# A change to a kernel

A Trainium2 kernel in raw Bass. Each change is traced through the code before it is run; then its result is given, and at the end why.

## The inputs

From the reference program:

~~~python
D_MODEL = 1024
BATCH = 1
SEQ = 512
DEPTH = 2
MEM_LEN = 256
D_FF = 2816
CONV_CH = 256
CONV_W = 31
SC_CH = 256
SC_W = 3
N_HEADS = 8
HEAD_DIM = 64
ATT_W = N_HEADS * HEAD_DIM
IDX_HEADS = 4
IDX_DIM = 64
TOPK_MAX = 256
Q_BLOCK = 128
ROPE_THETA = 10000.0
XA_HEADS = 4
XA_DIM = D_MODEL // XA_HEADS
MIX_W = CONV_CH + SC_CH + ATT_W
SPLIT_SIZES = (CONV_CH, CONV_CH,
               SC_CH, SC_CH, SC_CH,
               ATT_W, ATT_W, ATT_W,
               IDX_HEADS * IDX_DIM, IDX_DIM, IDX_HEADS)
N_IN = sum(SPLIT_SIZES)
SPLIT_POINTS = tuple(int(v) for v in np.cumsum(SPLIT_SIZES)[:-1])
IDX_SCALE = (IDX_HEADS ** -0.5) * (IDX_DIM ** -0.5)
RET_HEADS = 4
RET_QK_DIM = 64
RET_V_DIM = 128
RET_CHUNK = 128
DIFF_HEADS = 4
DIFF_HEAD_DIM = 64
DIFF_V_DIM = 2 * DIFF_HEAD_DIM
FFN_HIDDEN = ((int(math.ceil(8 * D_MODEL / 3)) + 255) // 256) * 256
NORM_EPS = 1e-6
RET_Q_W = RET_HEADS * RET_QK_DIM
RET_V_W = RET_HEADS * RET_V_DIM
DIFF_V_W = DIFF_HEADS * DIFF_V_DIM
def setup_inputs(seed=0):
    out = dict(first_inputs(seed))
    for name, value in second_inputs(seed + 1).items():
        if name != "x":
            out[name + "_2"] = value
    return out
def setup_inputs(seed=0):
    import zlib
    import numpy as np
    out = dict(_drawn_inputs(seed))
    spreads = {}
    factors = {'ffn1_norm': 3.291,
     'conf_ln_g': 4.903,
     'conf_ln_b': 4.841,
     'xa_norm': 8.0,
     'mem_norm': 8.0,
     'ffn2_norm': 5.337,
     'final_norm': 3.314,
     'ret_norm_2': 17.005,
     'diff_norm_2': 12.894,
     'ffn_norm_2': 2.979,
     'final_norm_2': 8.119}
    for name, (base, spread) in spreads.items():
        noise = np.random.default_rng([zlib.crc32(name.encode()), seed]).standard_normal(out[name].shape)
        drawn = base * np.exp(spread * noise) if base else spread * noise
        out[name] = __import__('jax').numpy.asarray(drawn.astype(out[name].dtype))
    for name, factor in factors.items():
        out[name] = (out[name] * factor).astype(out[name].dtype)
    return out
~~~

## The kernel

This version passes the check below. Parts that the changes do not touch are left out, as marked.

~~~python
import math
from contextlib import ExitStack, contextmanager
import numpy as np
import concourse.bass as bass
from concourse import mybir
F32 = mybir.dt.float32
F32R = mybir.dt.float32r
I32 = mybir.dt.int32
ACT = mybir.ActivationFunctionType
ALU = mybir.AluOpType
AX_X = mybir.AxisListType.X
P = 128
S = 512
D = 1024
F = 2816
KT = D // P
NQ = S // P
MEM = 256
RING = 4
CH = KT * P
BIG = 1e30
TAKEN = -3e38
EPS = 1e-6
LN_EPS = 1e-5
TAPS, SC_TAPS = 31, 3
TOPK = 128
ROUNDS = TOPK // 8
PAD, SC_PAD = TAPS - 1, SC_TAPS - 1
MADE, ADDED = 2 * TAPS, 2 * TAPS - 2
LOG_GAMMA = [math.log(1.0 - 2.0 ** (-5 - h)) for h in range(4)]
SLOPE = [2.0 ** (-8.0 * (h + 1) / 4) for h in range(4)]
LAM_INIT = [0.8 - 0.6 * math.exp(-0.3 * m) for m in range(2)]
TWO_PI = (6.28125, 0.0019350051879882812, 2 * math.pi - 6.28125 - 0.0019350051879882812)
ROUND = 1.5 * 2 ** 23
C_ID, C_ONE, C_ROT, C_DIST, C_NEG, C_DEC, C_BIG, C_INV = 0, 128, 256, 384, 896, 1408, 1920, 2048
C_N = C_INV + 1
G_FFN1, G_FINAL, G_MIX, G_XA, G_MEM, G_FFN2, G_ATTN2, G_FINAL2, G_FFNN2 = 0, 16, 24, 40, 56, 72, 88, 104, 112
G_DW, G_DWB = 128, 252
G_JOINT = 280
G_LNG, G_LNB, G_SC, G_RET, G_DIF = 256, 260, 264, 276, 278
G_N = 3 * P
IN1 = ([(3072, 68), (2816, 128), (2944, 128)]
       + [(128 * c, 128) for c in range(10)]
       + [(1280 + 128 * c, 128) for c in range(12)])
N_IN1 = len(IN1)
C_AV, C_AG, C_BG, C_CG, C_BH, C_Q, C_K, C_V = 3, 5, 7, 9, 11, 13, 17, 21
R_Q, R_K, R_V, R_G, D_Q, D_K, D_V = 0, 2, 4, 8, 12, 16, 20
NORM0 = R_G + 9
F_GROUPS = [(0, 8), (8, 8), (16, 6)]
F_TILES = F // P
N_FFN = 2 * F_TILES + KT * len(F_GROUPS)
O_MIX = N_FFN
O_OUT = O_MIX + len(IN1)
O_WQ = O_OUT + 8
O_KV = O_WQ + 8
O_WO = O_KV + 16
O_FFN2 = O_WO + 8
N_L1 = O_FFN2 + N_FFN
O2_OUT = 24
O2_FFN = O2_OUT + 8
N_L2 = O2_FFN + N_FFN
L1_AT = [0, N_L1]
L2_AT = [2 * N_L1, 2 * N_L1 + N_L2]
LAG = 3
ROPES, SCORES1, PV1 = 11, 48, 12
TAP_STEPS = range(7, 24)
def taps_at(c):
    n = len(TAP_STEPS)
    return range((c - TAP_STEPS[0]) * MADE // n, (c - TAP_STEPS[0] + 1) * MADE // n) if c in TAP_STEPS else range(0)
def rounds_before(p):
    return min(3 * ROUNDS, 3 * (p - 5) if p < 13 else 24 + 9 * (p - 13) // 4 if p < 21 else 42 + 2 * (p - 21))
WTILES = [0, 128, 384, 768]
def constants():
    c = np.zeros((P, C_N), np.float32)
    p = np.arange(P)[:, None]
    m = np.arange(S)[None, :]
    c[:, C_ID:C_ID + P] = np.eye(P)
    for j in range(P):
        c[j + 32 if j % 64 < 32 else j - 32, C_ROT + j] = -1.0 if j % 64 < 32 else 1.0
    dist = 384 + p - m
    c[:, C_DIST:C_DIST + S] = dist
    c[:, C_NEG:C_NEG + S] = np.where(dist >= 0, 0.0, -BIG)
    c[:, C_DEC:C_DEC + S] = np.where(m - p >= 0, m - p, 1e9)
    c[:, C_BIG:C_BIG + P] = np.where(np.arange(P)[None, :] <= p, 0.0, BIG)
    inv = (10000.0 ** (-np.arange(0, 64, 2) / 64)).astype(np.float32)
    c[:, C_INV] = inv[np.arange(P) % 32]
    c[:, C_ONE:C_ONE + P] = 1.0
    return c
class At:
    def __init__(self, base, i=0):
        self.base, self.i = base, i
        self.slot, self.no, self.turn = base % RING, base + 4 * i, base // RING + i
    def plus(self, c):
        return At(self.base + c, self.i)
class Chain:
    def __init__(self, sem):
        self.sem, self.base, self.k = sem, 0, 0
    def done(self, eng, ins):
        ins.then_inc(self.sem, 1)
        self.k += 1
        eng.wait_ge(self.sem, self.base + self.k)
    @contextmanager
    def loop(self, eng, start, end, per):
        base, k = self.base, self.k
        with eng.Fori(start, end) as i:
            self.base = base + (i - start) * per
            yield i
            assert self.k == k + per, f"per should be {self.k - k}"
        self.base, self.k = base, k + per * (end - start)
def two_blocks(nc, A, out):
    ctx = ExitStack()
    with ctx:
        def sb(name, shape, dt=F32):
            return ctx.enter_context(nc.sbuf_tensor(name, shape, dt))
        def sem(name):
            return ctx.enter_context(nc.semaphore(name))
# ... lines 117 to 124 left out
        mem = sb("mem", [P, 16140])
        with ExitStack() as operands:
            u_hi, u_lo, h_hi, h_lo = (
                operands.enter_context(nc.sbuf_tensor(n, [P, KT * S], F32R)) for n in ("u_hi", "u_lo", "h_hi", "h_lo"))
        spare = sb("spare", [P, 4 * KT * S])
        U_HI, U_LO, H_HI = 0, KT, 2 * KT
        bank = [ctx.enter_context(nc.psum_tensor(f"bank{i}", [P, S], F32)) for i in range(8)]
        def from_slot(n):
            return [bank[(n + i) % RING] for i in range(RING)] + bank[RING:]
        def view(at, n):
            return mem[:, at:at + n]
        def tile(t, k, n=1):
            if isinstance(k, int):
                return t[:, k * S:(k + n) * S]
            return t[:, bass.ds(k * S, n * S)]
        def col(k):
            return par[:, k:k + 1] if isinstance(k, int) else par[:, bass.ds(k, 1)]
        def f32(ap):
            return ap.bitcast(F32)
        ident, rot = const[:, C_ID:C_ID + P], const[:, C_ROT:C_ROT + P]
        ones = const[:, C_ONE:C_ONE + P]
        one = const[:, C_ONE:C_ONE + 1]
        y_buf = [view(13572, S), view(14084, S)]
        square, diag = y_buf
        rope_t = view(14596, S)
        sumsq = rope_t
        conv = [view(15108, S), view(15620, S)]
        gate_t, tanh_t, up_t = view(0, S), view(S, S), view(2 * S, S)
        sp = [tile(spare, U_HI + i) for i in range(4)]
        prob = [tile(spare, U_HI + 4 + i) for i in range(4)]
        px = [p_[:, 0:MEM] for p_ in prob]
        dsp = [[tile(spare, U_HI + 2 * b + i) for i in range(2)] for b in range(4)]
        dp = [[tile(spare, U_LO + 2 * b + i) for i in range(2)] for b in range(4)]
        q_t, k_t, v_t = view(0, 2048), view(2048, 2048), view(4096, 2048)
        work = [view(6144 + WTILES[t], P * (t + 1)) for t in range(NQ)]
        pt = [view(11520, 2048), view(7424, 2048)]
        q_idx = [view(7424 + S * h, S) for h in range(2)]
        a_pad = [view(9472 + (PAD + S) * i, PAD + S) for i in range(2)]
        k_idx = view(10556, S)
        yb_t = k_idx
        tap_t = [tile(spare, H_HI + 6 + i) for i in (0, 1, KT, KT + 1)]
        relu_t = [view(11520 + S * i, S) for i in range(2)]
        c_pad = [view(11520 + (SC_PAD + S) * i, SC_PAD + S) for i in range(2)]
        b_gate = [view(12548 + S * i, S) for i in range(2)]
        qx = view(0, 4096)
        km, vm = view(4096, 2048), view(6144, 2048)
        mem_in = view(8192, 2048)
        ptx = [view(10240 + 1024 * i, 1024) for i in range(2)]
        vx_t = [view(12800 + MEM * i, MEM) for i in range(2)]
        rq_t, rk_t, rv_t = view(0, 1024), view(1024, 1024), view(2048, 2048)
        dq_t, dk_t, dv_t = view(11264, 2048), view(2048, 2048), view(0, 2048)
        head_d = rope_t
        z_t = view(4096, 2048)
        table = [view(6144 + S * i, S) for i in range(2)]
        sd = view(7168, 2048)
        d_pt = [sd, view(9216, 2048)]
        gate_s = view(9216, 2048)
        zsq = conv
        x_in = view(0, 4096)
        par_in = view(8192, G_N)
        pos_i = view(9216, S).bitcast(I32)
        ang, turns, cos_half, x_sq = view(9728, S), view(10752, S), view(11264, S), view(11776, NQ * D)
        lam_in = view(10240, 2 * 4 * 64)
        y_out = tile(spare, U_HI, KT)
        z_in = view(2048, 4096)
        j_sq, j_sum = view(2048, 4096), view(6144, S)
        j_diag, j_scale = y_buf[0], view(11264, S)
        neg_max = [small[:, i:i + 1] for i in range(8)]
        row_sum = [small[:, 8 + i:9 + i] for i in range(8)]
        row_inv = [small[:, 16 + i:17 + i] for i in range(8)]
        var, inv = small[:, 24:28], small[:, 28:32]
        ln_var, ln_inv = small[:, 32:36], small[:, 36:40]
        w_idx = small[:, 40:56]
        max8 = small[:, 56:64]
        h_var, h_inv = small[:, 64:80], small[:, 80:96]
        minus_half = small[:, 96:112]
        neg_lam = small[:, 112:114]
        lam_s = small[:, 114:118]
# ... lines 203 to 205 left out
        D_BANK = ((4, 5), (0, 1))
        V_BANK = (7, 4)
        R_BANK = (6, 5)
        S_BANK, T_BANK = (4, 5, 3), (6, 7)
# ... lines 210 to 228 left out
        wi_tr, wi_set = sem("wi_tr"), sem("wi_set")
        idx_mm, idx_relu, idx_add = sem("idx_mm"), sem("idx_relu"), sem("idx_add")
        pads, a_tanh, a_glu = sem("pads"), sem("a_tanh"), sem("a_glu")
        tap_made, tap_added = sem("tap_made"), sem("tap_added")
# ... lines 233 to 245 left out
        chain_v, chain_a, chain_p = sem("chain_v"), sem("chain_a"), sem("chain_p")
        W = {n: A[n].rearrange("l (k p) n -> l p k n", p=P) for n in (
# ... lines 248 to 252 left out
            def load(p, w, l, k0, kn, c, width=P):
                sp_e.wait_ge(split, p.no + 1)
                dst = raw[:, p.slot, 0:kn * P].rearrange("p (k n) -> p k n", n=P)[:, :, 0:width]
                cols = slice(c, c + width) if isinstance(c, int) else bass.ds(c, width)
                sp_e.dma_start(dst, w[l, :, k0:k0 + kn, cols]).then_inc(raw_in[p.slot], 16)
            def load_ffn(n, l, gate, up, down, ahead=0):
                for f0, fn in F_GROUPS:
                    with sp_e.Fori(0 if f0 else ahead, fn // 2) as i:
                        for j in range(4):
                            load(At(n + j, i), W[up if j % 2 else gate], l, 0, KT, (i * 2 + (f0 + j // 2)) * P)
                    n = n + 2 * fn
                    with sp_e.Fori(0, 2) as i:
                        for j in range(4):
                            load(At(n + j, i), W[down], l, f0, fn, (i * 4 + j) * P)
                    n = n + 8
            def load_plain(n, l, name, chunks):
                with sp_e.Fori(0, chunks // 4) as i:
                    for j in range(4):
                        load(At(n + j, i), W[name], l, 0, KT, (i * 4 + j) * P)
# ... lines 272 to 322 left out
        def _(pe):
            mm = nc.tensor.matmul
            def chunk(p, rhs_hi, rhs_lo, kn=KT, last=None, n=S, ks=None):
# ... lines 326 to 330 left out
                for k in ks:
                    if last is not None and k >= kn - 2:
                        pe.wait_ge(last[0], last[1] - (kn - 1 - k))
                    w = slice(k * P, (k + 1) * P)
# ... lines 335 to 341 left out
            def stat(q):
                pe.wait_ge(sq_sum, 8 * q)
                for t in range(NQ):
                    ins = mm(bank[7][:, t:t + 1], sumsq[:, t * P:(t + 1) * P], one, start=True, stop=True)
                if q == 8:
                    for t in range(NQ):
                        ins = mm(bank[7][:, NQ + t:NQ + t + 1], j_sum[:, t * P:(t + 1) * P], one, start=True, stop=True)
                ins.then_inc(stat_mm, 1)
            def spread(q):
                pe.wait_ge(stat_diag, q + 1)
                mm(bank[7][:, :], ones, diag, start=True, stop=True).then_inc(stat_bc, 1)
            def first_two(p, q, j, **kw):
                last = (u_ready, 8 * q + 8)
                if j == 0:
                    pe.wait_ge(u_ready, 8 * q + 6)
                chunk(p, u_hi, u_lo, last=last if j == 0 else None)
                if j == (1 if q == 8 else 0) and q:
                    stat(q)
                if j == 1 and q and q != 8:
                    spread(q)
            def result_transpose(k):
                pe.wait_ge(z_rounded, k + 1)
                if k >= 2:
                    pe.wait_ge(x_set, 16 + k - 1)
                for t in range(NQ):
                    ins = nc.tensor.transpose(bank[4 + k % 2][:, t * P:(t + 1) * P], z_in[:, k * S + t * P:k * S + (t + 1) * P], ident)
                ins.then_inc(x_tr, 1)
            def ffn(n, q, f, end=False):
                for g, (f0, fn) in enumerate(F_GROUPS):
                    if g == 0:
                        if not q:
                            for k in range(KT):
                                pe.wait_ge(u_ready, k + 1)
                                chunk(At(n), u_hi, u_lo, ks=range(k, k + 1))
                        for j in range(0 if q else 1, 4):
                            first_two(At(n + j), q, j)
                            if not q and j == 1:
                                pe.wait_ge(par_in_set, 16 * 15)
                                for t in range(3):
                                    ins = nc.tensor.transpose(bank[6][:, t * P:(t + 1) * P], par_in[:, t * P:(t + 1) * P], ident)
                                ins.then_inc(par_tr, 1)
                            if not q and j == 2:
                                spread(0)
                    with pe.Fori(1 if g == 0 else 0, fn // 2) as i:
# ... lines 386 to 402 left out
            def plain(at, chunks, hi, lo, n=S, last=None):
                if last is not None:
                    pe.wait_ge(last[0], last[1] - 2)
                    for j in range(4):
                        chunk(At(at + j), hi, lo, n=n, last=last if j == 0 else None)
                with pe.Fori(0 if last is None else 1, chunks // 4) as i:
                    for j in range(4):
                        chunk(At(at + j, i), hi, lo, n=n)
            def rotate(r0, r, n, src, rows=P):
                pe.wait_ge(taken, n + RING + 1)
                if r >= 2:
                    pe.wait_ge(roped, r0 + r - 1)
                mm(bank[R_BANK[r % 2]][0:rows, :], rot[0:rows, 0:rows], src[0:rows, :], start=True, stop=True).then_inc(rot_mm, 1)
            def transposes(e, src, blocks, to, width=P):
                for j in range(blocks):
                    ins = nc.tensor.transpose(bank[to][:, j * P:(j + 1) * P], src[:, j * P:(j + 1) * P], ident)
                ins.then_inc(e, 1)
            def v_transpose(v0, i, n, c, blocks=NQ, src=None, banks=T_BANK):
                pe.wait_ge(taken, n + RING + 1)
                if i >= 2:
                    pe.wait_ge(v_set, v0 + i - 1)
                transposes(v_tr, src if src is not None else y_buf[c % 2], blocks, banks[c % 2])
            pe.wait_ge(first_in, 32)
            nc.tensor.transpose(bank[3][:, 0:2 * KT], par_in[0:2 * KT, 0:P], const[0:2 * KT, C_ID:C_ID + 2 * KT]).then_inc(par_tr, 1)
            for t in range(NQ):
                pe.wait_ge(x_landed[t], 16)
            for k in range(KT):
                if k >= 4:
                    pe.wait_ge(x_set, k - 3)
                for t in range(NQ):
                    ins = nc.tensor.transpose(bank[4 + k % 4][:, t * P:(t + 1) * P],
                                              x_in[:, t * D + k * P:t * D + (k + 1) * P], ident)
                ins.then_inc(x_tr, 1)
            for l in range(2):
                L = L1_AT[l]
                turned = from_slot(L + O_OUT)
                ffn(L, 4 * l, 2 * l)
                n0, q, r0 = L + O_MIX, 4 * l + 1, ROPES * l
                for c in range(N_IN1):
                    if c < 2:
                        first_two(At(n0 + c), q, c)
                    else:
                        chunk(At(n0 + c), u_hi, u_lo)
                    p = c - 1
                    if p == 0:
                        rotate(r0, 0, n0, y_buf[0], 64)
                        for t in range(NQ):
                            ins = nc.tensor.transpose(bank[7][:, 4 * t:4 * t + 4], y_buf[0][64:68, t * P:(t + 1) * P],
                                                      const[64:68, C_ID + 64:C_ID + 68])
                        ins.then_inc(wi_tr, 1)
                    if 1 <= p < 3:
                        rotate(r0, p, n0 + p, y_buf[p % 2])
                    if C_Q <= p < C_V:
                        rotate(r0, 3 + p - C_Q, n0 + p, y_buf[p % 2])
                    if p == 4:
                        pe.wait_ge(roped, r0 + 3)
                        pe.wait_ge(k_low, 16 * (l + 1))
                        for i in range(12):
                            t, h = 1 + i // 4, i % 4
                            rows = slice(64 * (h % 2), 64 * (h % 2) + 64)
                            if i >= 2:
                                pe.wait_ge(idx_relu, 12 * l + i - 1)
                            mm(bank[S_BANK[i % 2]][:, 0:P * (t + 1)], q_idx[h // 2][rows, t * P:(t + 1) * P],
                               k_idx[rows, 0:P * (t + 1)], start=True, stop=True).then_inc(idx_mm, 1)
                    if p >= C_V:
                        v_transpose(12 * l, p - C_V, n0 + p, p, banks=V_BANK)
                v_transpose(12 * l, 3, n0 + N_IN1 - 1, N_IN1 - 1, banks=V_BANK)
                s0, pv0 = SCORES1 * l, PV1 * l
                pe.wait_ge(roped, r0 + ROPES)
                pe.wait_ge(taken, n0 + N_IN1 + RING)
                pe.wait_ge(v_set, 12 * l + 4)
                def pv_sparse(h):
                    pe.wait_ge(t_set, s0 + 4 * h + 4)
                    if h >= 4 and h % 2 == 0:
                        pe.wait_ge(o_ready, PV1 * l + h // 2 - 1)
                    o = turned[(h // 2) % 2]
                    rows = slice(64 * (h % 2), 64 * (h % 2) + 64)
                    for j in range(NQ):
                        ins = mm(o[rows, j * P:S], v_t[:, j * S + 64 * h:j * S + 64 * h + 64],
                                 pt[h % 2][:, j * S + j * P:(j + 1) * S], start=j == 0, stop=j == NQ - 1)
                    ins.then_inc(pv_mm, 1)
                for i in range(32 + LAG + 2):
                    if i < 32:
                        h, t = i // 4, i % 4
                        rows = slice(64 * (h % 2), 64 * (h % 2) + 64)
                        if i >= 3:
                            pe.wait_ge(s_min, s0 + i - 2)
                        mm(turned[S_BANK[i % 3]][:, 0:P * (t + 1)],
                           q_t[rows, (h // 2) * S + t * P:(h // 2) * S + (t + 1) * P],
                           k_t[rows, (h // 2) * S:(h // 2) * S + P * (t + 1)], start=True, stop=True).then_inc(s_mm, 1)
                    n = i - LAG
                    if 0 <= n < 32:
                        pe.wait_ge(p_norm, s0 + n + 1)
                        if n >= 2:
# ... lines 497 to 569 left out
            for l in range(2):
                L = L2_AT[l]
# ... lines 572 to 574 left out
                def r_scores(h, j):
                    i = 4 * h + j
                    rows = slice(64 * (h % 2), 64 * (h % 2) + 64)
                    if i >= 2:
                        pe.wait_ge(r_dec, 16 * l + i - 1)
                    mm(bank[S_BANK[i % 2]][:, 0:S - j * P], rk_t[rows, (h // 2) * S + j * P:(h // 2) * S + (j + 1) * P],
                       rq_t[rows, (h // 2) * S + j * P:(h // 2 + 1) * S], start=True, stop=True).then_inc(r_mm, 1)
                def r_values(h, j):
                    pe.wait_ge(r_dec, 16 * l + 4 * h + j + 1)
                    if j == 0 and h >= 1:
                        pe.wait_ge(z_sq, e0 + h)
                    ins = mm(bank[6][:, j * P:S], rv_t[:, j * S + h * P:j * S + (h + 1) * P],
                             sd[:, j * S:(j + 1) * S - j * P], start=j == 0, stop=j == NQ - 1)
                    if j == NQ - 1:
                        ins.then_inc(rpv_mm, 1)
                def head_stat(h, first, to):
                    pe.wait_ge(z_sq, e0 + first + h + 1)
                    if first and h:
                        pe.wait_ge(z_norm, e0 + first + h)
                    for t in range(NQ):
                        ins = mm(turned[to][:, 4 * h + t:4 * h + t + 1], zsq[h % 2][:, t * P:(t + 1) * P], one,
                                 start=True, stop=True)
                    ins.then_inc(z_mm, 1)
                def head_spread(h, first, banks):
                    pe.wait_ge(h_d, e0 + first + h + 1)
                    if h >= 2 and not first:
                        pe.wait_ge(z_norm, e0 + first + h - 1)
                    mm(turned[banks[h % 2]][:, :], ones, head_d, start=True, stop=True).then_inc(h_bc, 1)
# ... lines 603 to 693 left out
        def _(act):
            a = nc.scalar.activation
            chain = Chain(chain_a)
            def round_weights(p, ahead=RING):
                act.wait_ge(raw_in[p.slot], (p.turn + (1 + ahead // 4)) * 16)
                if ahead:
                    act.wait_ge(tiles, p.no + 1)
                a(w_hi[:, p.slot, :], raw[:, p.slot, :], ACT.Copy).then_inc(rounded, 1)
            def finish(q, k, gain):
                a(tile(u_hi, k), tile(x, k), ACT.Copy, scale=col(gain)).then_inc(u_rounded, 1)
            def keep_rstd(q):
                act.wait_ge(stat_bc, q + 1)
                a(rstd[:, :], bank[7][:, :], ACT.Copy).then_inc(rstd_set, 1)
            def step(p, more=True):
                if more:
                    round_weights(p)
            def ffn(n, q, f, gain, more=True, joint=False):
                for g, (f0, fn) in enumerate(F_GROUPS):
                    def pair(p, f_at, h_at):
                        step(p)
                        act.wait_ge(taken, p.no + RING + 1)
                        a(tanh_t, gate_t, ACT.Tanh, scale=0.5).then_inc(f_tanh, 1)
                        step(p.plus(1))
                        act.wait_ge(f_prod, F_TILES * f + f_at + 1)
                        a(tile(h_hi, h_at), gate_t, ACT.Copy).then_inc(f_rounded, 1)
# ... lines 719 to 733 left out
                    def down(p, k, more):
                        step(p, more)
                        if end:
                            act.wait_ge(taken, p.no + RING + 1)
                            finish(q + 1, k, gain + k)
                        if end and joint:
                            a(tile(j_sq, k), tile(x, k), ACT.Square, scale=col(G_FINAL + k)).then_inc(j_squared, 1)
                    if end and not more:
                        for k in range(KT):
                            step(At(n + k), k < 4)
# ... lines 744 to 750 left out
            def plain_finish(n, q, gain):
                with act.Fori(0, 2) as i:
                    for j in range(4):
                        step(At(n + j, i))
                        act.wait_ge(taken, At(n + j, i).no + RING + 1)
                        finish(q, i * 4 + j, i * 4 + (gain + j))
            def v_store(i, c, dst, blocks=NQ, banks=T_BANK):
                act.wait_ge(v_tr, i + 1)
                a(dst, bank[banks[c % 2]][:, 0:blocks * P].rearrange("p (j n) -> p j n", n=P), ACT.Copy)\
                    .then_inc(v_set, 1)
            for k in range(KT):
                act.wait_ge(x_tr, k + 1)
                a(tile(x, k), bank[4 + k % 4][:, :], ACT.Copy).then_inc(x_set, 1)
                if k == 0:
                    act.wait_ge(par_set, 1)
                act.wait_ge(x_set, k + 1)
                finish(0, k, G_FFN1 + k)
                if k % 2:
                    round_weights(At(k // 2), 0)
            for t in range(NQ):
                act.wait_ge(x_landed[t], 16)
                a(x_sq[:, t * D:(t + 1) * D], x_in[:, t * D:(t + 1) * D], ACT.Square, accum_out=var[:, t:t + 1]).then_inc(x_squared, 1)
            act.wait_ge(tab_set, 1)
            act.wait_ge(pool_set, 3)
            a(sin_t[:, :], cos_t[:, :], ACT.Sin, scale=0.5)
            a(cos_half, cos_t[:, :], ACT.Sin, scale=0.5, bias=half_pi).then_inc(tab_sin, 1)
            act.wait_ge(par_set, 2)
            a(lam_s, lam_s, ACT.Exp).then_inc(tab_sin, 1)
            keep_rstd(0)
            act.wait_ge(par_set, 3)
            for l in range(2):
                L = L1_AT[l]
                turned = from_slot(L + O_OUT)
                ffn(L, 4 * l, 2 * l, G_MIX + 8 * l)
                n0, q, r0 = L + O_MIX, 4 * l + 1, ROPES * l
                for c in range(N_IN1):
                    step(At(n0 + c))
                    if c == 1:
                        keep_rstd(q)
                    p = c - 1
                    if p == 4:
                        for i in range(12):
                            act.wait_ge(idx_mm, 12 * l + i + 1)
                            if i >= 2:
                                act.wait_ge(idx_add, 12 * l + i - 1)
                            n = P * (i // 4 + 2)
                            a(relu_t[i % 2][:, 0:n], bank[S_BANK[i % 2]][:, 0:n], ACT.Relu).then_inc(idx_relu, 1)
                    if c in (C_AG, C_AG + 1):
                        act.wait_ge(taken, n0 + c + RING + 1)
                        a(y_buf[c % 2], y_buf[c % 2], ACT.Tanh, scale=0.5).then_inc(a_tanh, 1)
                    for n in taps_at(c):
                        i, j = n % 2, n // 2
                        if n < 2:
                            act.wait_ge(a_glu, 4 * l + i + 1)
                        if n >= 6:
                            act.wait_ge(tap_added, ADDED * l + n - 5)
                        w, src = col(G_DW + 2 * (TAPS * l + j) + i), a_pad[i][:, j:j + S]
                        if j == 0:
                            ins = a(conv[i], src, ACT.Identity, scale=w, bias=col(G_DWB + 2 * l + i))
                        else:
                            ins = a(tap_t[n % 4], src, ACT.Copy, scale=w)
                        ins.then_inc(tap_made, 1)
                    if c in (C_BH + 3, C_BH + 5):
                        i = (c - C_BH - 3) // 2
                        act.wait_ge(y_made, 2 * l + i + 1)
                        a(tile(h_hi, 2 + i), yb_t, ACT.Copy).then_inc(y_rounded, 1)
                    if p >= C_V:
                        i = p - C_V
                        v_store(12 * l + i, p, v_t.rearrange("p (j n) -> p j n", j=NQ)[:, :, i * P:(i + 1) * P], banks=V_BANK)
                v_store(12 * l + 3, N_IN1 - 1, v_t.rearrange("p (j n) -> p j n", j=NQ)[:, :, 3 * P:4 * P], banks=V_BANK)
                s0 = SCORES1 * l
                for i in range(32 + LAG + 3):
                    n = i - LAG
                    if 0 <= n < 32:
                        h, t = n // 4, n % 4
                        act.wait_ge(t_mm, s0 + n + 1)
                        if h >= 2 and t == 0:
                            act.wait_ge(pv_mm, PV1 * l + h - 1)
# ... lines 829 to 902 left out
            for l in range(2):
                L = L2_AT[l]
                turned = from_slot(L + O2_OUT)
                q, v0, e0 = 8 + 2 * l, 24 + 8 * l, 8 * l
                def decay(h):
                    if h >= 2:
                        act.wait_ge(r_dec, 16 * l + 4 * (h - 2) + 4)
                    a(table[h % 2], const[:, C_DEC:C_DEC + S], ACT.Exp, scale=LOG_GAMMA[h]).then_inc(dec_set, 1)
                def head_square(h, first, done, to):
                    act.wait_ge(done, (4 * l if done is rpv_mm else 2 * PV1 + 4 * l) + h + 1)
                    if h >= 2:
                        act.wait_ge(z_mm, e0 + first + h - 1)
                    a(tile(z_t, h), turned[to][:, :], ACT.Copy)
                    a(zsq[h % 2], turned[to][:, :], ACT.Square).then_inc(z_sq, 1)
                def head_round(h, first):
                    act.wait_ge(z_norm, e0 + first + h + 1)
                    a(tile(h_hi, first + h), tile(z_t, h), ACT.Copy).then_inc(o_rounded, 1)
# ... lines 920 to 980 left out
        def _(v):
            tt, ts, stt = nc.vector.tensor_tensor, nc.vector.tensor_scalar, nc.vector.scalar_tensor_tensor
            chain = Chain(chain_v)
            def rest_of_weights(p, ahead=RING):
                v.wait_ge(rounded, p.no + ahead + 1)
                tt(w_lo[:, p.slot, :], raw[:, p.slot, :], f32(w_hi[:, p.slot, :]), ALU.subtract).then_inc(split, 1)
            def rest(dst_hi, dst_lo, src, scale, e):
                stt(dst_lo, src, scale, f32(dst_hi), ALU.mult, ALU.subtract).then_inc(e, 1)
            def scaled(dst, p, factor=1.0, rows=P):
                v.wait_ge(tiles, p.no + 1)
                stt(dst[0:rows, :], bank[p.slot][0:rows, :], factor, rstd[0:rows, :], ALU.mult, ALU.mult).then_inc(taken, 1)
            def make_diag(values, to, e):
                for t in range(NQ):
                    ins = ts(to[:, t * P:(t + 1) * P], ident, values[:, t:t + 1], None, ALU.mult)
                ins.then_inc(e, 1)
# ... lines 996 to 1010 left out
            def finish(q, k, gain):
                v.wait_ge(u_rounded, k + 8 * q + 1)
                rest(tile(u_hi, k), tile(u_lo, k), tile(x, k), col(gain), u_ready)
            def residual(p, k, factor):
                v.wait_ge(tiles, p.no + 1)
                stt(tile(x, k), bank[p.slot][:, :], factor, tile(x, k), ALU.mult, ALU.add).then_inc(taken, 1)
            def result(k):
                v.wait_ge(x_tr, 8 + k + 1)
                nc.vector.tensor_copy(y_out.rearrange("p (t d) -> p t d", t=NQ)[:, :, k * P:(k + 1) * P],
                                      bank[4 + k % 2][:, :].rearrange("p (t n) -> p t n", n=P)).then_inc(x_set, 1)
            def ffn(n, q, f, gain, factor, more=True):
                for g, (f0, fn) in enumerate(F_GROUPS):
                    def gate(p, f_at):
                        if f_at is not None:
                            v.wait_ge(f_ready, F_TILES * f + (f_at - 1) + 1)
                        v.wait_ge(tiles, p.no + 1)
                        tt(gate_t, bank[p.slot][:, :], rstd[:, :], ALU.mult).then_inc(taken, 1)
                    def up(p, f_at, h_at):
                        v.wait_ge(tiles, p.no + 1)
                        tt(up_t, bank[p.slot][:, :], rstd[:, :], ALU.mult).then_inc(taken, 1)
                        v.wait_ge(f_tanh, F_TILES * f + f_at + 1)
                        chain.done(v, stt(gate_t, tanh_t, 1.0, gate_t, ALU.add, ALU.mult))
                        tt(gate_t, gate_t, up_t, ALU.mult).then_inc(f_prod, 1)
                        rest_of_weights(p)
                        v.wait_ge(f_rounded, F_TILES * f + f_at + 1)
                        rest(tile(h_hi, h_at), tile(h_lo, h_at), gate_t, 1.0, f_ready)
# ... lines 1037 to 1052 left out
                    end = g == len(F_GROUPS) - 1
                    if end and not more:
                        for k in range(KT):
                            residual(At(n + k), k, factor)
# ... lines 1057 to 1070 left out
            def plain_finish(n, q, gain):
                with v.Fori(0, 2) as i:
                    for j in range(4):
                        residual(At(n + j, i), i * 4 + j, 1.0)
                        rest_of_weights(At(n + j, i))
                        finish(q, i * 4 + j, i * 4 + (gain + j))
            def normalise(i, p, s_at):
                v.wait_ge(p_exp, s_at + 1)
                chain.done(v, nc.vector.reciprocal(row_inv[i % 4], row_sum[i % 4]))
                ts(p, p, row_inv[i % 4], None, ALU.mult).then_inc(p_norm, 1)
# ... lines 1081 to 1124 left out
            for l in range(2):
                L = L1_AT[l]
# ... lines 1127 to 1129 left out
                def combine(r, p, dst, rows=P, between=None):
                    v.wait_ge(rot_mm, r0 + r + 1)
                    chain.done(v, tt(rope_t[0:rows, :], bank[R_BANK[r % 2]][0:rows, :], sin_t[0:rows, :], ALU.mult))
                    if between:
                        between()
                    v.wait_ge(cos_mul, r0 + r + 1)
                    tt(dst[0:rows, :], rope_t[0:rows, :], y_buf[p % 2][0:rows, :], ALU.add).then_inc(roped, 1)
                    v.wait_ge(roped, r0 + r + 1)
                def top_rounds(first, last):
                    for n in range(first, min(last, 3 * ROUNDS)):
                        w = work[1 + n // ROUNDS]
                        chain.done(v, nc.vector.max(max8, w))
                        chain.done(v, nc.vector.match_replace(w, max8, w, TAKEN))
                def take(c):
# ... lines 1144 to 1156 left out
                    elif c < C_BH:
                        if c == C_CG:
                            for i in range(2):
                                chain.done(v, nc.vector.memset(c_pad[i][:, 0:SC_PAD], 0.0))
                        scaled(c_pad[c - C_CG][:, SC_PAD:], at)
                    elif c < C_Q:
                        scaled(y_buf[c % 2], at)
                        v.wait_ge(taken, n0 + c + RING + 1)
                        cp = c_pad[c - C_BH][:, SC_PAD:]
                        chain.done(v, tt(cp, cp, y_buf[c % 2], ALU.mult))
                    elif c < C_K:
                        scaled(y_buf[c % 2], at, -0.125)
                    else:
                        if c >= C_V + 2:
                            v.wait_ge(v_tr, 12 * l + c - 2 - C_V + 1)
                        scaled(y_buf[c % 2], at)
                def rounds():
                    top_rounds(rounds_before(p), rounds_before(p + 1))
                for c in range(N_IN1):
                    if c == 0:
                        rest_of_weights(At(n0))
                        norm_scale(q)
                        continue
                    if c == 1:
                        v.wait_ge(rstd_set, q + 1)
                        take(0)
                    take(c)
                    rest_of_weights(At(n0 + c))
                    p = c - 1
                    if p == 0:
                        combine(0, 0, k_idx, 64)
                        v.wait_ge(wi_tr, l + 1)
                        ts(w_idx, bank[7][:, 0:16], 1.0 / 16, None, ALU.mult).then_inc(wi_set, 1)
                    if 1 <= p < 3:
                        combine(p, p, q_idx[p - 1])
                    if p == 4:
                        v.wait_ge(wi_set, l + 1)
                        for i in range(12):
                            t, h = 1 + i // 4, i % 4
                            v.wait_ge(idx_relu, 12 * l + i + 1)
                            if h:
                                v.wait_ge(idx_add, 12 * l + i)
                            n = P * (t + 1)
                            base = work[t] if h else const[:, C_NEG + S - n:C_NEG + S]
                            stt(work[t], relu_t[i % 2][:, 0:n], w_idx[:, 4 * t + h:4 * t + h + 1], base, ALU.mult, ALU.add)\
                                .then_inc(idx_add, 1)
                        v.wait_ge(idx_add, 12 * l + 12)
                    if p in (C_AG, C_AG + 1):
                        i = p - C_AG
                        v.wait_ge(a_tanh, 2 * l + i + 1)
                        ap = a_pad[i][:, PAD:]
                        stt(ap, y_buf[p % 2], 1.0, ap, ALU.add, ALU.mult).then_inc(a_glu, 1)
                        v.wait_ge(a_glu, 4 * l + i + 1)
                    if p in (C_BH + 1, C_BH + 3):
                        i = (p - C_BH - 1) // 2
                        if i:
                            v.wait_ge(y_ready, 4 * l + 1)
                        g = G_SC + 2 * SC_TAPS * l + i
                        chain.done(v, ts(yb_t, c_pad[i][:, 0:S], col(g), None, ALU.mult))
                        for j in (1, 2):
                            chain.done(v, stt(yb_t, c_pad[i][:, j:j + S], col(g + 2 * j), yb_t, ALU.mult, ALU.add))
                        tt(yb_t, yb_t, b_gate[i], ALU.mult).then_inc(y_made, 1)
                    if p in (C_BH + 2, C_BH + 4):
                        i = (p - C_BH - 2) // 2
                        v.wait_ge(y_rounded, 4 * l + i + 1)
                        rest(tile(h_hi, 2 + i), tile(h_lo, 2 + i), yb_t, 1.0, y_ready)
                    if C_Q <= p < C_K:
                        combine(3 + p - C_Q, p, tile(q_t, p - C_Q), between=rounds)
                    if C_K <= p < C_V:
                        combine(3 + p - C_Q, p, tile(k_t, p - C_K), between=rounds)
                    if p >= 5 and not C_Q <= p < C_V:
                        rounds()
                for t in range(1, NQ):
                    ins = ts(work[t], work[t], TAKEN / 2, BIG, ALU.is_gt, ALU.mult)
                ins.then_inc(masked, 1)
                v.wait_ge(masked, l + 1)
                s0 = SCORES1 * l
                for i in range(32 + LAG + 3):
                    if i < 32:
                        t = i % 4
                        n = P * (t + 1)
                        v.wait_ge(s_mm, s0 + i + 1)
                        mask = work[t] if t else const[:, C_BIG:C_BIG + P]
                        nc.vector.tensor_tensor_reduce(sp[i % 4][:, 0:n], turned[S_BANK[i % 3]][:, 0:n], mask, 1.0, BIG,
                                                       ALU.add, ALU.min, neg_max[i % 4]).then_inc(s_min, 1)
                    if 1 <= i < 33:
                        normalise(i - 1, prob[(i - 1) % 4][:, 0:P * ((i - 1) % 4 + 1)], s0 + i - 1)
                    n = i - LAG - 3
                    if n >= 0 and n % 8 == 7:
                        g = n // 8
                        v.wait_ge(o_rounded, PV1 * l + g + 1)
                        rest(tile(h_hi, 4 + g), tile(h_lo, 4 + g), turned[g % 2][:, :], 1.0, o_ready)
                    if i == 9:
                        v.wait_ge(ln_mean, l + 1)
                        for c in range(2):
                            stt(conv[c], turned[2][:, :], -1.0 / 256, conv[c], ALU.mult, ALU.add).then_inc(ln_cent, 1)
                    if i == 12:
                        v.wait_ge(ln_mm, l + 1)
                        ts(ln_var, turned[2][:, 0:NQ], 1.0 / 256, LN_EPS, ALU.mult, ALU.add).then_inc(ln_v, 1)
                    if i == 14:
                        v.wait_ge(ln_i, l + 1)
                        make_diag(ln_inv, rope_t, ln_d)
                    if i == 16:
                        v.wait_ge(ln_bc, l + 1)
                        for c in range(2):
                            tt(conv[c], turned[2][:, :], conv[c], ALU.mult).then_inc(ln_y, 1)
                    if i in (19, 20):
# ... lines 1264 to 1308 left out
                for i in range(16 + LAG + 3):
                    if i < 16:
                        v.wait_ge(s_mm, s0 + i + 1)
                        nc.vector.tensor_reduce(neg_max[i % 4], turned[S_BANK[i % 3]][:, 0:MEM], AX_X, ALU.min).then_inc(s_min, 1)
                    if 1 <= i < 17:
                        normalise(i - 1, px[(i - 1) % 4], s0 + i - 1)
# ... lines 1315 to 1323 left out
            for l in range(2):
                L = L2_AT[l]
                turned = from_slot(L + O2_OUT)
                q, v0, e0 = 8 + 2 * l, 24 + 8 * l, 8 * l
                def head_var(heads, h0, h1, to):
                    v.wait_ge(z_mm, e0 + heads)
                    ts(h_var[:, 4 * h0:4 * h1], turned[to][:, 4 * h0:4 * h1], 1.0 / P, EPS, ALU.mult, ALU.add).then_inc(h_v, 1)
                def head_diag(h, first):
                    v.wait_ge(h_i, 5 * l + (2 + h if first else 1))
                    make_diag(h_inv[:, 4 * h:4 * h + 4], head_d, h_d)
                def head_norm(h, first, gain, src):
                    v.wait_ge(h_bc, e0 + first + h + 1)
                    z = tile(z_t, h)
                    ins = stt(z, z, col(gain + l), src, ALU.mult, ALU.mult)
                    if first == 0:
                        chain.done(v, ins)
                        ins = stt(z, z, 0.5, tile(gate_s, h), ALU.mult, ALU.mult)
                    ins.then_inc(z_norm, 1)
                def head_rest(h, first):
                    v.wait_ge(o_rounded, 2 * PV1 + e0 + first + h + 1)
                    rest(tile(h_hi, first + h), tile(h_lo, first + h), tile(z_t, h), 1.0, o_ready)
# ... lines 1345 to 1402 left out
                for i in range(16 + LAG + 2):
                    if i < 16:
# ... lines 1405 to 1412 left out
                        for j in range(2):
                            ins = nc.vector.tensor_tensor_reduce(
                                dsp[b][j][:, 0:n], turned[D_BANK[i % 2][j]][:, 0:n], table[h % 2][:, S - n:S], 1.0, 2 * BIG,
                                ALU.add, ALU.min, neg_max[2 * b + j])
                        ins.then_inc(s_min, 1)
                    if 1 <= i < 17:
# ... lines 1419 to 1449 left out
        def _(pool):
            tt, ts = nc.gpsimd.tensor_tensor, nc.gpsimd.tensor_scalar
            chain = Chain(chain_p)
            def add_square(k):
                chain.done(pool, tt(square, tile(x, k), tile(x, k), ALU.mult))
                tt(sumsq, sumsq, square, ALU.add).then_inc(sq_sum, 1)
            def clear_sum():
                chain.done(pool, nc.gpsimd.memset(sumsq, 0.0))
# ... lines 1458 to 1472 left out
            def norm_inv(q):
                pool.wait_ge(stat_var, q + 1)
                if q == 8:
                    chain.done(pool, tt(j_inv, j_var, minus_half[:, 0:NQ], ALU.pow))
                tt(inv, var, minus_half[:, 0:NQ], ALU.pow).then_inc(stat_inv, 1)
# ... lines 1478 to 1482 left out
            for l in range(2):
                L = L1_AT[l]
# ... lines 1485 to 1491 left out
                def times_cos(r, p, rows=P):
                    pool.wait_ge(rot_mm, r0 + r + 1)
                    y = y_buf[p % 2][0:rows, :]
                    tt(y, y, cos_t[0:rows, :], ALU.mult).then_inc(cos_mul, 1)
# ... lines 1496 to 1498 left out
                for c in range(4, N_IN1):
                    p = c - 1
                    if C_Q <= p < C_V:
                        times_cos(3 + p - C_Q, p)
                    for n in taps_at(c):
                        if n < 2:
# ... lines 1505 to 1523 left out
            for l in range(2):
                L = L2_AT[l]
# ... lines 1526 to 1538 left out
INPUTS = [
# ... lines 1540 to 1545 left out
def kernel(**inputs):
    import concourse.bacc as bacc
    from concourse.bass_utils import run_bass_kernel_spmd as run
    nc = bacc.Bacc("TRN2", target_bir_lowering=False, num_devices=1)
    arrays = {f"in_{name}": np.ascontiguousarray(inputs[name]) for name in INPUTS}
    arrays["in_consts"] = constants()
    aps = {name[3:]: nc.dram_tensor(name, a.shape, mybir.dt.from_np(a.dtype), kind="ExternalInput").ap()
           for name, a in arrays.items()}
    out = nc.dram_tensor("out", (1, S, D), F32, kind="ExternalOutput").ap()
    two_blocks(nc, aps, out)
    r = run(nc, [arrays], core_ids=[0])
    return r.results[0]["out"]
~~~

## The check

Each version is built for the chip and then run in the instruction-level simulator with its race detector on. The run must end, and the outputs must be finite and agree with the reference within bounds. A version can fail by a data race, a semaphore race, a deadlock, NaN or inf, wrong values, a read of memory that it has not written, or a refusal by the build. The simulator fills memory that was never written with NaN and refuses most reads of bytes that still belong to an earlier tile. The race detector takes semaphore waits and drains, with what follows from them, as order. Queue order serves between TensorE's matmuls and transposes, except in the row-tile case below; on another engine it does not order a compute instruction's write after an earlier compute instruction's read, whatever the distance. It also counts as data races, when nothing orders them, two engines on one PSUM bank and 32-partition quadrant, reads included; two matmuls from different row tiles of one tiling mode into one bank and quadrant; and two Pool instructions in which different Q7 cores both read or both write the same 16 partitions, the cores being counted from each operand's start partition. A wait on an engine's compute instruction covers its earlier compute instructions. Most reads of SBUF or PSUM bytes last written under another tensor's name are refused, padding included.

## Change 1, to the kernel above

~~~diff
--- before.py
+++ after.py
@@ -68,7 +68,7 @@
     n = len(TAP_STEPS)
     return range((c - TAP_STEPS[0]) * MADE // n, (c - TAP_STEPS[0] + 1) * MADE // n) if c in TAP_STEPS else range(0)
 def rounds_before(p):
-    return min(3 * ROUNDS, 3 * (p - 5) if p < 13 else 24 + 9 * (p - 13) // 4 if p < 21 else 42 + 2 * (p - 21))
+    return min(3 * ROUNDS, 3 * (p - 6) if p < 14 else 24 + 9 * (p - 14) // 4 if p < 22 else 42 + 3 * (p - 22))
 WTILES = [0, 128, 384, 768]
 def constants():
     c = np.zeros((P, C_N), np.float32)
@@ -457,7 +457,8 @@
                     if p == 4:
                         pe.wait_ge(roped, r0 + 3)
                         pe.wait_ge(k_low, 16 * (l + 1))
-                        for i in range(12):
+                    if 4 <= p < 10:
+                        for i in (2 * p - 8, 2 * p - 7):
                             t, h = 1 + i // 4, i % 4
                             rows = slice(64 * (h % 2), 64 * (h % 2) + 64)
                             if i >= 2:
@@ -788,8 +789,8 @@
                     if c == 1:
                         keep_rstd(q)
                     p = c - 1
-                    if p == 4:
-                        for i in range(12):
+                    if 4 <= p < 10:
+                        for i in (2 * p - 8, 2 * p - 7):
                             act.wait_ge(idx_mm, 12 * l + i + 1)
                             if i >= 2:
                                 act.wait_ge(idx_add, 12 * l + i - 1)
@@ -1191,7 +1192,8 @@
                         combine(p, p, q_idx[p - 1])
                     if p == 4:
                         v.wait_ge(wi_set, l + 1)
-                        for i in range(12):
+                    if 4 <= p < 10:
+                        for i in (2 * p - 8, 2 * p - 7):
                             t, h = 1 + i // 4, i % 4
                             v.wait_ge(idx_relu, 12 * l + i + 1)
                             if h:
@@ -1200,7 +1202,8 @@
                             base = work[t] if h else const[:, C_NEG + S - n:C_NEG + S]
                             stt(work[t], relu_t[i % 2][:, 0:n], w_idx[:, 4 * t + h:4 * t + h + 1], base, ALU.mult, ALU.add)\
                                 .then_inc(idx_add, 1)
-                        v.wait_ge(idx_add, 12 * l + 12)
+                        if p % 2:
+                            v.wait_ge(idx_add, 12 * l + 2 * p - 6)
                     if p in (C_AG, C_AG + 1):
                         i = p - C_AG
                         v.wait_ge(a_tanh, 2 * l + i + 1)
@@ -1224,7 +1227,7 @@
                         combine(3 + p - C_Q, p, tile(q_t, p - C_Q), between=rounds)
                     if C_K <= p < C_V:
                         combine(3 + p - C_Q, p, tile(k_t, p - C_K), between=rounds)
-                    if p >= 5 and not C_Q <= p < C_V:
+                    if p >= 6 and not C_Q <= p < C_V:
                         rounds()
                 for t in range(1, NQ):
                     ins = ts(work[t], work[t], TAKEN / 2, BIG, ALU.is_gt, ALU.mult)
~~~

### Trace

**Step 1. The hunks.**
- `rounds_before`: the schedule of top-k rounds is shifted by one p, and the last piece is steeper.
- PE: the 12 index matmuls (banks 4 and 5, `q_idx`, `k_idx`, `idx_mm`, `idx_relu`) go from p = 4 to two per trip at p = 4..9, with i = 2p-8 and 2p-7.
- ACT: the 12 Relu writes of `relu_t` are spread the same way (`idx_mm`, `idx_add`, `idx_relu`).
- DVE: the 12 accumulations into `work[t]` are spread the same way (`idx_relu`, `idx_add`).
- DVE: the closing wait becomes `12 * l + 2 * p - 6`, at odd p.
- DVE: the guard of `rounds()` goes from p >= 5 to p >= 6.

**Step 2. The round schedule.** `IN1` has 3 + 10 + 12 = 25 entries, so c ends at 24 and p at 23.
- The new values are p=6: 0, p=7: 3, p=13: 21, p=14: 24, p=21: 24+15 = 39, p=22: 42, p=23: 45, p=24: 48.
- The pieces join, and the last call `top_rounds(45, 48)` reaches 3*ROUNDS = 48.
- From p = 13 to 20 the rounds run through `between=rounds`; at the other trips they run through the p >= 6 guard. All 48 rounds run once.

**Step 3. Is each `work[t]` complete before its first round?**
- `work[1]` takes i = 0..3, at p = 4 and 5. At p = 5 the wait is `12*l + 2*5 - 6` = 12l+4. Round 0 is at p = 6.
- `work[2]` takes i = 4..7 and is waited for at p = 7 (12l+8). Round 16 falls at p = 11, since `rounds_before(11)` = 15.
- `work[3]` takes i = 8..11 and is waited for at p = 9 (12l+12). Round 32 falls at p = 17, where `rounds_before(17)` = 30.
- Inside a group, `if h: v.wait_ge(idx_add, 12 * l + i)` orders each accumulation behind the previous one, also across trips. These buffers are safe.

**Step 4. Can the spread handshake deadlock?** The middle trip p = 6 (c = 7) has i = 4 and 5.
- PE waits for `idx_relu` 12l+3 and 12l+4; the first is from p = 5, and the second is also from p = 5 (i = 3).
- ACT waits for `idx_mm` 12l+5 and 12l+6, and for `idx_add` 12l+3 and 12l+4, the last from DVE at p = 5.
- DVE waits for `idx_relu` 12l+5 and 12l+6.
- ACT then enters the taps and waits for `a_glu`, which DVE posts at p = 5 and p = 6 after its index work.

No cycle shows in these lines. The waits inside `chunk` and `take` are partly left out and are not assumed.

**Step 5. Banks 4 and 5.** The index matmuls end at p = 9. The next printed user of these banks in this phase is `rotate`, whose r = 3 goes to `R_BANK[1]` = 5 at p = 13. It waits for `taken` at n0 + 13 + RING + 1. DVE posts that in `take(13)`, after its wait for `idx_relu` 12l+12 at p = 9, and that count follows ACT's read of the last bank. `V_BANK` comes only at p = 21. The banks hold up.

**Step 6. Operands living longer.** `q_idx` lies at 7424..8447, `work` at 6144..7423, `a_pad` at 9472..10555 and `k_idx` at 10556..11067. `yb_t` is `k_idx`, first written at p = C_BH+1 = 12. DVE has by then waited for `idx_relu` 12l+12, which implies that the last matmul reading `k_idx` is complete. That reuse is ordered.

**Step 7. `relu_t` living longer.** The definitions are `relu_t = [view(11520 + S * i, S) ...]` and `c_pad = [view(11520 + (SC_PAD + S) * i, SC_PAD + S) ...]`.
- `relu_t[0]` is 11520..12031 and `relu_t[1]` is 12032..12543.
- `c_pad[0]` is 11520..12033 and `c_pad[1]` is 12034..12547.

The same columns of `mem` serve both. In the earlier version the index work ended at c = 5, before C_CG = 9. Does it still end before `c_pad` is filled? At c = 9, p = 8 and i = 8, 9; at c = 10, p = 9 and i = 10, 11. It does not.

**Step 8. DVE at c = 9.** `take(c)` comes before the index block. With c == C_CG it runs `nc.vector.memset(c_pad[i][:, 0:SC_PAD], 0.0)` for both pads, then `scaled(c_pad[c - C_CG][:, SC_PAD:], at)`, which writes 11522..12033. The memset of `c_pad[1]` writes 12034..12035.

DVE's earlier reads of `relu_t` (i = 6, 7) are closed by the wait for `idx_add` 12l+8 at p = 7. The opposite direction needs the ACT side.

**Step 9. ACT at c = 9.** After `step(At(n0 + 9))` it takes i = 8: t = 3 and n = 512, so it writes 11520..12031. Is this ordered against DVE's `scaled` of step 8?
- `act.wait_ge(idx_add, 12 * l + i - 1)` asks for 12l+7, posted by the accumulation i = 6 at c = 8, before `take(9)`.
- `act.wait_ge(idx_mm, 12 * l + 9)` follows PE's matmul, whose own wait is `idx_relu` 12l+7, an ACT signal.
- `step` waits for `tiles` n0+10, from PE, and for `raw_in`. The load behind `raw_in` waits for a `split` count that DVE reaches at `rest_of_weights` of an earlier chunk; the one of chunk 9 itself waits for `rounded`, which this very ACT step posts.
- PE's chunk 9 fills the slot whose `taken` belongs to chunk 5; the waits in `chunk` are left out, but it cannot wait for `taken` of chunk 9, which reads its own result.

So no ACT wait covers `take(9)`. In the other direction, `take(9)` waits for `tiles` from PE, not for `idx_relu` 12l+9; that wait comes later in DVE's order. Two engines write the same SBUF bytes with nothing between them. The Trainium architecture page says that engines run in parallel and synchronise only through semaphores, and that unsynchronised concurrent access is a real hazard.

**Step 10. Remaining places.** ACT's i = 9 writes 12032..12543, over the zero pad of `c_pad[1]` and the last two columns of `c_pad[0]`. At c = 10, `scaled(c_pad[1])` meets relu i = 11 in the same way, and i = 10 overwrites `c_pad[0]` again. Even if timing let each accumulation read good Relu data, the short convolution at p = 12 and 14 would use destroyed `c_pad` contents. Wrong values would therefore follow as well, though later.

**Step 11. Forecast.** The semaphore counts, the rounds and the PSUM banks close. The SBUF overlap does not. The race detector should report ACT's `relu_t[0]` write against DVE's `c_pad[0]` write at c = 9 of the first layer, on every schedule. Wrong values rank second, because they show only in the final comparison.

Verdict before the run: it fails with a data race (chance of passing: 3 in 100).

### Result

The version failed with a data race.

~~~text
RaceCondition: Single-core race (core 0)
WRITE(mem) without proper synchronization with prior op WRITE(mem) which is DVE instruction #303, but this WRITE is only synchronized with DVE instructions through #295.
Prior Instruction I-20326 : DVE Memset wait:S[chain_v]>=52 out=[dt.float32@mem_set+11520:[[16140, 128], [1, 2]]] mode=Const constant=0  update:S[chain_v]++1
Current Instruction I-15133 : ACT Activation wait:S[idx_add]>=7 out=[dt.float32@mem_set+11520:[[16140, 128], [1, 512]]] in=[dt.float32@bank4_set:[[512, 128], [1, 512]], 0, 1, 0] func=ActivationFunctionType.Relu  update:S[idx_relu]++1
  Fil
~~~

## Trying a fix

Steps 7 to 9 found this fault. Prior #303 is DVE's `c_pad[0]` memset at 11520, two columns; the current Relu from bank 4, with `idx_add` >= 7, is i = 8 writing `relu_t[0]`, synchronised only through #295. While the index work runs to p = 9 and `c_pad` is filled from c = 9, the repair must supply separate columns; 8448..9471, between `q_idx` and `a_pad`, are exactly enough.

~~~diff
--- before.py
+++ after.py
@@ -164,5 +164,5 @@
         yb_t = k_idx
         tap_t = [tile(spare, H_HI + 6 + i) for i in (0, 1, KT, KT + 1)]
-        relu_t = [view(11520 + S * i, S) for i in range(2)]
+        relu_t = [view(8448 + S * i, S) for i in range(2)]
         c_pad = [view(11520 + (SC_PAD + S) * i, SC_PAD + S) for i in range(2)]
         b_gate = [view(12548 + S * i, S) for i in range(2)]
~~~

`relu_t` no longer meets either `c_pad`, so steps 9 and 10 both close without a new wait. The new columns are shared with `pt[1]`, `mem_in`, `par_in` and `pos_i`. Earlier PE reads precede `idx_mm`, and the later `pt[1]` writes follow `idx_add` through `p_norm` and `t_mm`. No semaphore count changes. The remaining risk is a use or ordering in left-out lines, and a fault hidden behind the first. Chance of passing: 88 in 100.

The patched version passed the check.

The run confirms that moving `relu_t` to 8448..9471 closes the race and that the check finds no second fault; the patched version was not run on a chip. It cures the fault, because the scratch no longer shares a byte with `c_pad`, and it adds no wait. The spread of the index work over p = 4..9 is kept. The forecast's ordering of `pt[1]` writes rests partly on left-out lines. Its list of sharers is not complete: the new columns also lie under `sd` (7168..9215) and under `d_pt[1]` and `gate_s` (both from 9216). Those are used in the second block, after the index work of both layers, and their order too rests partly on left-out lines.

## Why change 1 failed

Two engines' writes to the same bytes need an order between them, from semaphore waits or what follows from them; that rule comes from the check and the message. In the first kernel all twelve Relus ran at p = 4, and DVE's wait for `idx_relu` 12l+12 preceded `take(9)`.

A chip would be harmed: Relu i = 10 waits for `idx_add` 12l+9, which DVE posts after `take(9)`, so it overwrites the stored `c_pad[0]` in any case (not run).

The trace in hindsight. The trace's forecast was right. Step 7 decided it by laying `relu_t` over `c_pad`, and step 9 by showing which count the Relu waits for. The message names the memset, which step 8 lists before `scaled` in the same `take(9)`. Step 9 sets aside the left-out waits of `chunk` by inference, and the reported missing order agrees with it. Step 4's doubt about unseen waits is settled by the patched version passing.

To carry over. When work is spread over later loop trips, recompute the column ranges of its scratch views and check each against buffers sharing that memory that hold data in those trips. Where both must hold data at once, as here, only separate columns serve; where the last use of one can come before the first write of the other, an order by semaphore waits between the two is enough.
